# A change to a kernel

A Trainium2 kernel in Tile for eight cores. Each change is traced through the code before it is run; then its result is given, and at the end why.

## The inputs

From the reference program:

~~~python
D_MODEL = 1024
BATCH = 1
SEQ = 256
DEPTH = 1
CHUNK = 64
N_META = 16
CONV_CH = D_MODEL
CONV_WIDTH = 31
FOX_HEADS = 16
FOX_HEAD_DIM = 64
FOX_WIDTH = FOX_HEADS * FOX_HEAD_DIM
Q_BLOCK = 128
N_EXPERTS = 32
TOP_K = 4
D_EXPERT = D_MODEL
SWIGLU_ALPHA = 1.702
SWIGLU_LIMIT = 7.0
MOE_BLOCK = 256
RMS_EPS = 1e-5
LN_EPS = 1e-5
FORGET_BIAS_INIT = 3.0
OFF_GLU = 0
OFF_Q = OFF_GLU + 2 * CONV_CH
OFF_K = OFF_Q + FOX_WIDTH
OFF_V = OFF_K + FOX_WIDTH
OFF_F = OFF_V + FOX_WIDTH
OFF_GA = OFF_F + FOX_HEADS
OFF_GB = OFF_GA + D_MODEL
IN_COLS = OFF_GB + D_MODEL
kernel_name = 'hybrid_conv_fox_moe_streaming_block'
_drawn_inputs = setup_float32
def setup_float32(seed: int = 0) -> dict:
    key = jax.random.key(0)
    ks = jax.random.split(key, 24)
    f32 = jnp.float32
    nrm = lambda k, shape, s: jax.random.normal(k, shape, f32) * s
    b_in = nrm(ks[4], (DEPTH, IN_COLS), 0.02).at[:, OFF_F:OFF_GA].add(FORGET_BIAS_INIT)
    return {
        'x': nrm(ks[0], (BATCH, SEQ, D_MODEL), 1.0),
        'meta_tokens': nrm(ks[1], (N_META, D_MODEL), 1.0),
        'attn_norm_g': 1.0 + nrm(ks[2], (DEPTH, D_MODEL), 0.05),
        'w_in': nrm(ks[3], (DEPTH, D_MODEL, IN_COLS), D_MODEL ** -0.5),
        'b_in': b_in,
        'conv_w': nrm(ks[5], (DEPTH, CONV_WIDTH, CONV_CH), CONV_WIDTH ** -0.5),
        'conv_b': nrm(ks[6], (DEPTH, CONV_CH), 0.02),
        'conv_ln_g': 1.0 + nrm(ks[7], (DEPTH, CONV_CH), 0.05),
        'conv_ln_b': nrm(ks[8], (DEPTH, CONV_CH), 0.02),
        'w_conv_out': nrm(ks[9], (DEPTH, CONV_CH, D_MODEL), CONV_CH ** -0.5),
        'w_attn_out': nrm(ks[10], (DEPTH, FOX_WIDTH, D_MODEL), FOX_WIDTH ** -0.5),
        'w_mix_out': nrm(ks[11], (DEPTH, D_MODEL, D_MODEL), D_MODEL ** -0.5),
        'ffn_norm_g': 1.0 + nrm(ks[12], (DEPTH, D_MODEL), 0.05),
        'router_w': nrm(ks[13], (DEPTH, D_MODEL, N_EXPERTS), D_MODEL ** -0.5),
        'router_b': nrm(ks[14], (DEPTH, N_EXPERTS), 0.01),
        'w_gu': nrm(ks[15], (DEPTH, N_EXPERTS, D_MODEL, 2 * D_EXPERT), D_MODEL ** -0.5),
        'b_gu': nrm(ks[16], (DEPTH, N_EXPERTS, 2 * D_EXPERT), 0.01),
        'w_down': nrm(ks[17], (DEPTH, N_EXPERTS, D_EXPERT, D_MODEL), D_EXPERT ** -0.5),
        'b_down': nrm(ks[18], (DEPTH, N_EXPERTS, D_MODEL), 0.01),
        'final_norm_g': 1.0 + nrm(ks[19], (D_MODEL,), 0.05),
    }
def setup_float32(seed=0):
    import zlib
    import numpy as np
    out = dict(_drawn_inputs(seed))
    spreads = {}
    factors = {'b_gu': 8.0, 'b_down': 8.0}
    for name, (base, spread) in spreads.items():
        noise = np.random.default_rng([zlib.crc32(name.encode()), seed]).standard_normal(out[name].shape)
        drawn = base * np.exp(spread * noise) if base else spread * noise
        out[name] = __import__('jax').numpy.asarray(drawn.astype(out[name].dtype))
    for name, factor in factors.items():
        out[name] = (out[name] * factor).astype(out[name].dtype)
    return out
def setup_inputs():
    return {k: jnp.asarray(v).astype(jnp.bfloat16) for k, v in setup_float32(0).items()}
~~~

## The kernel

This version passes the check below. Parts that the changes do not touch are left out, as marked.

~~~python
import contextlib
import concourse.bass as bass
from concourse import mybir
BF = mybir.dt.bfloat16
F32 = mybir.dt.float32
OP = mybir.AluOpType
AF = mybir.ActivationFunctionType
AXL = mybir.AxisListType
GROUP = [list(range(8))]
AX = ("core_a", "core_b", "hbm")
CAP = 64
NE = 4
def input_shard_spec():
    return {
        "w_gu": (None, AX, None, None),
        "w_down": (None, AX, None, None),
        "b_gu": (None, AX, None),
        "b_down": (None, AX, None),
        "conv_w": (None, None, AX),
        "conv_b": (None, AX),
        "conv_ln_g": (None, AX),
        "conv_ln_b": (None, AX),
# ... lines 23 to 26 left out
def kernel(tc, ins, outs):
# ... lines 28 to 30 left out
    with es:
        const = es.enter_context(tc.tile_pool(name="const", bufs=1))
        wp = es.enter_context(tc.tile_pool(name="wp", bufs=8))
# ... lines 34 to 36 left out
        early = mid.enter_context(tc.tile_pool(name="early", bufs=1))
        xt = early.tile([128, 2, 1024], BF, name="xt")
        mt = early.tile([16, 1024], BF, name="mt")
        weights = [[wp.tile([128, 8, 1024], BF, name="wt") for _ in range(3)]]
# ... lines 41 to 44 left out
        rowa = early.tile([39, 128], BF, name="rowa")
        rowb = early.tile([10, 128], BF, name="rowb")
# ... lines 47 to 50 left out
        wf = early.tile([128, 8, 4], BF, name="wf")
        bf4 = early.tile([4, 1], BF, name="bf4")
        wgrp = {}
        chain = []
        DEPTH = 4
        def sload(out, in_, throttle=True):
            d = nc.sync.dma_start(out=out, in_=in_)
            if throttle and len(chain) >= DEPTH:
                tc.add_manual_dep(d.ins, chain[-DEPTH].ins.name, mybir.DependencyInfo(mybir.DependencyClass.Sync, mybir.DependencyReason.DATA), reason="dma depth")
            chain.append(d)
        def wcols(name, off, throttle=True):
            w = early.tile([128, 8, 128], BF, name="w_" + name, tag="wg", bufs=5)
            for hf in range(2):
                sload(w[:, 4 * hf:4 * hf + 4, :], win[:, 4 * hf:4 * hf + 4, bass.ds(sp_pid * 128 + off, 128)], throttle)
            wgrp[name] = w
# ... lines 66 to 75 left out
        wco = const.tile([128, 8, 128], BF, name="wco")
        wao = const.tile([128, 8, 128], BF, name="wao")
# ... lines 78 to 80 left out
        wmix = const.tile([128, 1024], BF, name="wmix")
# ... lines 82 to 85 left out
        xo = const.tile([128, 256], BF, name="xo")
        for c in range(4):
            smalls.append((xo[32 * c:32 * c + 32, :], ins["x"][0].rearrange("(t r) n -> t r n", t=2)[:, bass.ds(sp_pid * 16, 16), c * 256:c * 256 + 256]))
        fg = const.tile([128, 256], BF, name="fg")
        ng = const.tile([128, 256], BF, name="ng")
        rw = const.tile([128, 8, 32], BF, name="rw")
        rbb = const.tile([32, 32], BF, name="rbb")
        bgg = const.tile([8, NE, 128], BF, name="bgg")
        bgu = const.tile([8, NE, 128], BF, name="bgu")
        bdn = const.tile([NE, 1024], BF, name="bdn")
# ... lines 96 to 102 left out
        def wload(out, in_, throttle):
            sload(out, in_, throttle)
            if smalls and len(chain) % 2:
                o, i = smalls.pop(0)
                nc.sync.dma_start(out=o, in_=i)
        def load_expert(e, tiles, load, k0=0):
            for k in range(k0, 8):
                load(tiles[0][:, k, :], ins["w_gu"][0, e, k * 128:(k + 1) * 128, 0:1024])
            for k in range(8):
                load(tiles[1][:, k, :], ins["w_gu"][0, e, k * 128:(k + 1) * 128, 1024:2048])
            wdv = ins["w_down"][0, e].rearrange("(k p) c -> p k c", p=128)
            for c in range(4):
                for hf in range(2):
                    load(tiles[2][:, 2 * c + hf, :].rearrange("p (k n) -> p k n", k=4), wdv[:, 4 * hf:4 * hf + 4, c * 256:c * 256 + 256])
        for e in range(NE):
            if e > 0:
                weights.append([wp.tile([128, 8, 1024], BF, name="wt") for _ in range(3)])
            load_expert(e, weights[e], lambda o, i: wload(o, i, e < 3), 1 if e == 0 else 0)
        warm = const.tile([128, 2], F32, name="warm")
        nc.vector.memset(warm[:], 0.0)
        ident = const.tile([128, 128], BF, name="ident")
        gp.memset(ident[:], 1.0)
        gp.affine_select(out=ident[:], in_=ident[:], pattern=[[-1, 128]], compare_op=OP.is_equal, fill=0.0, base=0, channel_multiplier=1)
        onesf = const.tile([128, 128], F32, name="onesf")
        nc.vector.memset(onesf[:], 1.0)
        mhalf = const.tile([128, 3], F32, name="mhalf")
        nc.vector.memset(mhalf[:], -0.5)
        identf = const.tile([128, 128], F32, name="identf")
        gp.tensor_copy(identf[:], ident[:])
        cmask = const.tile([128, 128], BF, name="cmask")
        gp.memset(cmask[:], 0.0)
        gp.affine_select(out=cmask[:], in_=cmask[:], pattern=[[-1, 128]], compare_op=OP.is_ge, fill=-1.0e30, base=0, channel_multiplier=1)
        selh = early.tile([4, 2, 128], BF, name="selh")
        msk = early.tile([4, 2], F32, name="msk")
# ... lines 137 to 139 left out
        lnw = const.tile([128, 1], BF, name="lnw")
        gp.memset(lnw[:], 1.0 / 1024)
        ones4 = early.tile([4, 272], F32, name="ones4")
# ... lines 143 to 145 left out
        ps = mid.enter_context(tc.tile_pool(name="ps", bufs=2, space=bass.MemoryType.PSUM))
        BA, BB, BQ, BK, BV, BGA, BGB, CB, LG, LB = range(10)
        ET = mybir.EngineType
        order = tc.manual_schedule(engines={ET.PE, ET.Activation, ET.DVE})
        order.__enter__()
        V, A, T = nc.vector, nc.scalar, nc.tensor
        A.activation(warm[:, 0:1], warm[:, 1:2], AF.Exp)
        pra = ps.tile([128, 39], BF, name="tr")
        T.transpose(pra[:], rowa[:], ident[0:39, 0:39])
        cola = const.tile([128, 8], F32, name="cola")
        V.tensor_copy(cola[:], pra[:, 0:8])
        hcw = early.tile([128, 31], F32, name="hcw")
        V.tensor_scalar(out=hcw[:], in0=pra[:, 8:39], scalar1=0.5, scalar2=None, op0=OP.mult)
        diag = early.tile([128, 31, 128], BF, name="diag")
        def diags(a, b):
            for w in range(a, b):
                V.tensor_scalar(out=diag[:, w, :], in0=ident[:], scalar1=hcw[:, w:w + 1], scalar2=None, op0=OP.mult)
        ssq = early.tile([128, 3], F32, name="ssq")
        gp.memset(ssq[:], 1.0)
        sqj = early.tile([128, 1024], BF, name="sqj")
        sqk = early.tile([128, 1024], BF, name="sqk", tag="dg")
        xnT = early.tile([128, 8, 272], BF, name="xnT")
        diags(0, 10)
        A.activation(sqj[:], xt[:, 0, :], AF.Square, scale=1.0 / 32, accum_out=ssq[:, 0:1])
        for k in range(8):
            pt = ps.tile([128, 272], BF, name="tr" if k % 4 < 2 else "sc")
# ... lines 172 to 179 left out
        V.scalar_tensor_tensor(out=sqk[:], in0=xt[:, 1, :], scalar=1.0 / 1024, in1=xt[:, 1, :], op0=OP.mult, op1=OP.mult, accum_out=ssq[:, 1:2])
        A.activation(sqj[0:16, :], mt[:], AF.Square, scale=1.0 / 32, accum_out=ssq[0:16, 2:3])
        rst = early.tile([128, 3], F32, name="rst")
        V.tensor_scalar(out=ssq[:], in0=ssq[:], scalar1=1e-5, scalar2=None, op0=OP.add)
        gp.tensor_tensor(out=rst[:], in0=ssq[:], in1=mhalf[:, 0:3], op=OP.pow)
        rbc = early.tile([128, 272], F32, name="rbc")
        def mm8(name, lo=0):
            w = wgrp[name]
            p = ps.tile([128, 272], F32, name="mm")
            for k in range(8):
                T.matmul(p[:, 0:272 - lo], w[:, k, :], xnT[:, k, lo:272], start=(k == 0), stop=(k == 7))
            return p
        def scaled(name, p, lo=0):
            o = early.tile([128, 272], F32, name="o_" + name, tag="o", bufs=3)
            V.tensor_tensor(out=o[:, 0:272 - lo], in0=p[:, 0:272 - lo], in1=rbc[:, lo:272], op=OP.mult)
            return o
        pb = mm8("b")
        prow = ps.tile([128, 10], BF, name="tr")
        T.transpose(prow[:], rowb[:], ident[0:10, 0:10])
        diags(10, 14)
        colv = const.tile([128, 10], F32, name="colv")
        V.tensor_copy(colv[:], prow[:])
        half = const.tile([128, 10], F32, name="half")
        V.tensor_scalar(out=half[:], in0=colv[:], scalar1=0.5, scalar2=None, op0=OP.mult)
        dgr = early.tile([128, 272], F32, name="dgr")
        V.tensor_scalar(out=dgr[0:16, 0:16], in0=ident[0:16, 0:16], scalar1=rst[0:16, 2:3], scalar2=None, op0=OP.mult)
# ... lines 206 to 208 left out
        prb = ps.tile([128, 272], F32, name="tr")
# ... lines 210 to 214 left out
        sgb = early.tile([128, 272], F32, name="sgb")
        A.activation(sgb[:], ob[:], AF.Tanh, bias=half[:, BB:BB + 1], scale=0.5)
        oa = scaled("a", pa)
        V.tensor_scalar(out=oa[:], in0=oa[:], scalar1=colv[:, BA:BA + 1], scalar2=None, op0=OP.add)
        glu = early.tile([128, 286], BF, name="glu")
        gp.memset(glu[:, 0:14], 0.0)
        V.scalar_tensor_tensor(out=glu[:, 14:286], in0=sgb[:], scalar=1.0, in1=oa[:], op0=OP.add, op1=OP.mult)
        gp.tensor_copy(wf[:, :, 2:4], wf[:, :, 0:2])
        pf = ps.tile([128, 272], F32, name="mm")
        for k in range(8):
            T.matmul(pf[0:4, :], wf[:, k, :], xnT[:, k, :], start=(k == 0), stop=(k == 7))
        pc = ps.tile([128, 256], F32, name="acc")
# ... lines 227 to 229 left out
        bff = early.tile([4, 1], F32, name="bff")
        gp.tensor_copy(bff[:], bf4[:])
        zf = early.tile([4, 272], F32, name="zf")
        V.tensor_tensor(out=zf[:], in0=pf[0:4, :], in1=rbc[0:4, :], op=OP.mult)
        V.tensor_scalar(out=zf[:], in0=zf[:], scalar1=bff[:], scalar2=None, op0=OP.add)
        za = early.tile([4, 272], F32, name="za")
        A.activation(za[:], zf[:], AF.Abs)
        A.activation(za[:], za[:], AF.Exp, scale=-1.0)
        V.tensor_scalar(out=zf[:], in0=zf[:], scalar1=0.0, scalar2=None, op0=OP.min)
        A.activation(za[:], za[:], AF.Ln, bias=1.0)
        ub = early.tile([128, 256], BF, name="ub")
        V.tensor_scalar(out=ub[:], in0=pc[:], scalar1=colv[:, CB:CB + 1], scalar2=None, op0=OP.add)
        usq = early.tile([128, 256], BF, name="usq")
# ... lines 243 to 245 left out
        pst = ps.tile([128, 4], F32, name="tr")
# ... lines 247 to 250 left out
        stl = early.tile([128, 4], F32, name="stl")
        V.tensor_copy(stl[:], pst[:])
        stall = const.tile([128, 8, 4], F32, name="stall")
        with tc.collective(replica_groups=GROUP, shared_outs=[stall[:]], sems=1, stream="u") as cc:
            (r,) = cc.sems
            n = cc.remote_dma_broadcast_einops(stall[:], stl[:], remote_sem=r, repeat="R p f -> S p R f")
            cc.wait_inc(r, n, acquire=[stall[:]])
        ok = scaled("k", pk)
        u = early.tile([128, 256], F32, name="u")
        kT = early.tile([128, 272], BF, name="kT")
        V.tensor_scalar(out=kT[:], in0=ok[:], scalar1=colv[:, BK:BK + 1], scalar2=None, op0=OP.add)
        pq = mm8("q", lo=16)
        oq = scaled("q", pq, lo=16)
        qT = early.tile([128, 256], BF, name="qT")
        V.tensor_scalar(out=qT[:], in0=oq[:, 0:256], scalar1=colv[:, BQ:BQ + 1], scalar2=None, op0=OP.add)
        V.tensor_tensor(out=za[:], in0=za[:], in1=zf[:], op=OP.subtract)
        cum = zf
        V.tensor_tensor_scan(out=cum[:], data0=ones4[:], data1=za[:], initial=0.0, op0=OP.mult, op1=OP.add)
        chi = early.tile([4, 272], BF, name="chi")
        V.tensor_scalar(out=chi[:], in0=cum[:], scalar1=8.0, scalar2=None, op0=OP.mult)
        clo = za
        V.scalar_tensor_tensor(out=clo[:], in0=cum[:], scalar=8.0, in1=chi[:], op0=OP.mult, op1=OP.subtract)
        V.tensor_scalar(out=clo[:], in0=clo[:], scalar1=msk[:, 1:2], scalar2=None, op0=OP.mult)
        ck = early.tile([4, 272], BF, name="ck")
        V.scalar_tensor_tensor(out=ck[:], in0=chi[:], scalar=msk[:, 0:1], in1=clo[:], op0=OP.mult, op1=OP.add)
        V.tensor_scalar(out=u[:], in0=pc[:], scalar1=colv[:, CB:CB + 1], scalar2=None, op0=OP.add)
        mx = early.tile([128, 4], F32, name="mx")
        sm = early.tile([128, 4], F32, name="sm")
        pT_A = early.tile([128, 2, 256], BF, name="pT_A")
        pT_M = early.tile([16, 2, 256], BF, name="pT_M")
        pT_B = early.tile([128, 2, 128], BF, name="pT_B")
        sps, prs = [], []
        def scores(i):
            qt, h = i // 2, i % 2
            nk = 144 + 128 * qt
            sp = ps.tile([128, 272], F32, name="sc")
# ... lines 287 to 292 left out
            p = early.tile([128, 272], BF, name="P%d" % i)
            A.activation(p[:, 0:nk], sp[:, 0:nk], AF.Exp, bias=mx[:, i:i + 1], scale=0.125, accum_out=sm[:, i:i + 1])
            prs.append(p)
        def normalise(i):
            nk = 144 + 128 * (i // 2)
            p = prs[i]
            V.reciprocal(sm[:, i:i + 1], sm[:, i:i + 1])
            V.tensor_scalar(out=p[:, 0:nk], in0=p[:, 0:nk], scalar1=sm[:, i:i + 1], scalar2=None, op0=OP.mult)
# ... lines 301 to 303 left out
        for i, (lo, n) in enumerate(((0, 16), (16, 128), (144, 128))):
            pv = ps.tile([128, 272], F32, name="mm")
            for k in range(8):
                T.matmul(pv[0:n, 0:128], xnT[:, k, lo:lo + n], wgrp["v"][:, k, :], start=(k == 0), stop=(k == 7))
            v = early.tile([128, 128], BF, name="v%d" % i)
            A.mul(v[0:n, :], pv[0:n, 0:128], rst[0:n, (2, 0, 1)[i]:(2, 0, 1)[i] + 1])
            vt.append(v)
        st = early.tile([128, 4], F32, name="st")
        V.reduce_sum(st[:], stall[:].rearrange("p r s -> p s r"), axis=AXL.X)
        msq = early.tile([128, 2], F32, name="msq")
        V.tensor_tensor(out=msq[:], in0=st[:, 0:2], in1=st[:, 0:2], op=OP.mult)
        V.tensor_tensor(out=msq[:], in0=st[:, 2:4], in1=msq[:], op=OP.subtract)
        rn = early.tile([128, 4], F32, name="rn")
        V.tensor_scalar(out=msq[:], in0=msq[:], scalar1=0.0, scalar2=1e-5, op0=OP.max, op1=OP.add)
# ... lines 318 to 321 left out
        V.scalar_tensor_tensor(out=rn[:, 2:4], in0=st[:, 0:2], scalar=-1.0, in1=rn[:, 0:2], op0=OP.mult, op1=OP.mult)
        dg = early.tile([128, 4, 128], F32, name="dg")
# ... lines 324 to 326 left out
        tA = ps.tile([128, 2, 256], BF, name="tr")
        tM = ps.tile([16, 2, 256], BF, name="tr")
        tB = ps.tile([128, 2, 128], BF, name="mm")
        def ptrans(i):
            qt, h = i // 2, i % 2
            qs = slice(qt * 128, qt * 128 + 128)
            T.transpose(tM[:, h, qs], prs[i][:, 0:16], ident[:])
            T.transpose(tA[:, h, qs], prs[i][:, 16:144], ident[:])
            if qt == 1:
                T.transpose(tB[:, h, :], prs[i][:, 144:272], ident[:])
        ptrans(0)
        ptrans(1)
        plb = ps.tile([128, 2, 256], F32, name="acc")
# ... lines 340 to 342 left out
        V.tensor_tensor(out=u[:], in0=u[:], in1=plb[:, 0, :], op=OP.mult)
        V.tensor_tensor(out=u[:], in0=u[:], in1=plb[:, 1, :], op=OP.add)
        lth = early.tile([128, 256], F32, name="lth", tag="sgb")
        A.activation(lth[:], u[:], AF.Tanh, bias=half[:, LB:LB + 1], scale=half[:, LG:LG + 1])
        z = early.tile([128, 256], F32, name="z")
        V.tensor_scalar(out=z[:], in0=u[:], scalar1=colv[:, LG:LG + 1], scalar2=colv[:, LB:LB + 1], op0=OP.mult, op1=OP.add)
        sl = early.tile([128, 256], BF, name="sl")
        V.scalar_tensor_tensor(out=sl[:], in0=lth[:], scalar=1.0, in1=z[:], op0=OP.add, op1=OP.mult)
        sall = const.tile([128, 8, 256], BF, name="sall")
        aall = const.tile([128, 8, 256], BF, name="aall")
        def agc(dst, src, nm):
            with tc.collective(replica_groups=GROUP, shared_outs=[dst[:]], sems=1, stream=nm) as cc:
                (r,) = cc.sems
                n = cc.remote_dma_broadcast_einops(dst[:], src[:], remote_sem=r, repeat="R p f -> S p R f")
                cc.wait_inc(r, n, acquire=[dst[:]])
        agc(sall, sl, "s")
        ptrans(2)
# ... lines 360 to 363 left out
        po = ps.tile([128, 256], F32, name="acc")
# ... lines 365 to 369 left out
        at = early.tile([128, 256], BF, name="at")
        V.tensor_scalar(out=at[:], in0=po[:], scalar1=colv[:, BV:BV + 1], scalar2=None, op0=OP.add)
        agc(aall, at, "a")
        tg = []
        for i, nm in enumerate(("ga", "gb")):
            og = scaled(nm, mm8(nm, lo=16), lo=16)
            g = const.tile([128, 256], F32, name="t" + nm)
# ... lines 377 to 381 left out
        late = mid.enter_context(tc.tile_pool(name="late", bufs=1, reuse_waits="tile"))
        ps = mid.enter_context(tc.tile_pool(name="ps2", bufs=1, space=bass.MemoryType.PSUM, reuse_waits="tile"))
        ut = late.tile([128, 128], BF, name="ut")
        gp.memset(ut[:], 1.0)
        gp.affine_select(out=ut[:], in_=ut[:], pattern=[[1, 128]], compare_op=OP.is_gt, fill=0.0, base=0, channel_multiplier=-1)
        ones = late.tile([128, 128], BF, name="ones")
        gp.memset(ones[:], 1.0)
        iota = late.tile([128, CAP], F32, name="iota")
        gp.iota(iota[:], pattern=[[1, CAP]], base=1, channel_multiplier=0, allow_small_or_imprecise_dtypes=True)
        b4 = late.tile([128, 4, 32], F32, name="b4")
# ... lines 392 to 395 left out
        sum32 = late.tile([128, 2, 32], BF, name="sum32")
# ... lines 397 to 399 left out
        rwf = late.tile([128, 8, 32], F32, name="rwf")
        gp.tensor_copy(rwf[:], rw[:])
        pA = ps.tile([128, 256], F32, name="b0")
        for k in range(8):
            nc.tensor.matmul(pA[:], wco[:, k, :], sall[:, k, :], start=(k == 0), stop=(k == 7))
        m1 = late.tile([128, 256], F32, name="m1", tag="g")
        nc.vector.scalar_tensor_tensor(out=m1[:], in0=tg[0][:], scalar=1.0, in1=pA[:], op0=OP.add, op1=OP.mult)
        pB = ps.tile([128, 256], F32, name="b1")
        for k in range(8):
            nc.tensor.matmul(pB[:], wao[:, k, :], aall[:, k, :], start=(k == 0), stop=(k == 7))
        m2 = late.tile([128, 256], F32, name="m2", tag="uu")
        nc.vector.scalar_tensor_tensor(out=m2[:], in0=tg[1][:], scalar=1.0, in1=pB[:], op0=OP.add, op1=OP.mult)
        mg = late.tile([128, 256], BF, name="mg")
        nc.vector.scalar_tensor_tensor(out=mg[:], in0=m1[:], scalar=0.5, in1=m2[:], op0=OP.mult, op1=OP.add)
        def a2a(dst, srcs, stream):
            with tc.collective(replica_groups=GROUP, shared_outs=[dst[:]], sems=1, stream=stream) as cc:
                (r,) = cc.sems
                n = 0
                for t in range(2):
                    n += cc.remote_dma_broadcast_einops(dst[:, t, :], srcs[t][:], remote_sem=r, rearrange="R (S p) n -> S (R p) n", sizes={"S": 8})
                cc.wait_inc(r, n, acquire=[dst[:]])
        def ag(dst, src, stream):
            with tc.collective(replica_groups=GROUP, shared_outs=[dst[:]], sems=1, stream=stream) as cc:
                (r,) = cc.sems
                n = 0
                for c in range(4):
                    n += cc.remote_dma_broadcast_einops(dst[:, :, c, :], src[32 * c:32 * c + 32, :], remote_sem=r, repeat="R (t p) n -> S (R p) t n", sizes={"t": 2})
                cc.wait_inc(r, n, acquire=[dst[:]])
        def gather_sum(p, src):
            for t in range(2):
                for c in range(4):
                    nc.tensor.matmul(p[32 * c:32 * c + 32, :], sum32[:, t, :], src[:, t, c * 256:c * 256 + 256], start=False, stop=(t == 1), tile_position=(0, 32 * c), skip_group_check=True)
        def tok_rstd(src, tag):
            junk = late.tile([128, 256], BF, name="junk")
            sq = late.tile([128, 1], F32, name="sq" + tag)
            nc.scalar.activation(junk[:], src, AF.Square, scale=1.0 / 32, accum_out=sq[:])
            pr = ps.tile([128, 1], F32, name="b3")
            nc.tensor.matmul(pr[:], b4f, sq[:], start=True, stop=True)
            rs = late.tile([128, 1], F32, name="rs" + tag)
            nc.vector.tensor_scalar(out=sq[:], in0=pr[:], scalar1=1e-5, scalar2=None, op0=OP.add)
            gp.tensor_tensor(out=rs[:], in0=sq[:], in1=mhalf[:, 0:1], op=OP.pow)
            return rs
        mixps = []
        for t in range(2):
            mixp = late.tile([128, 1024], BF, name="mixp%d" % t)
            for hh in range(2):
                pm = ps.tile([128, 512], F32, name="b%d" % (4 + 2 * t + hh))
# ... lines 447 to 452 left out
        mixr = late.tile([128, 2, 1024], BF, name="mixr")
        a2a(mixr, mixps, "m")
        ph = ps.tile([128, 256], F32, name="b2")
        nc.tensor.matmul(ph[:], ident[:], xo[:], start=True, stop=False, skip_group_check=True)
        gather_sum(ph, mixr)
        rs = tok_rstd(ph[:], "h")
        h2f = late.tile([128, 256], F32, name="h2f")
        nc.vector.tensor_tensor(out=h2f[:], in0=ph[:], in1=fg[:], op=OP.mult)
        hn = late.tile([128, 256], BF, name="hn")
        nc.vector.tensor_scalar(out=hn[:], in0=h2f[:], scalar1=rs[:], scalar2=None, op0=OP.mult)
        hnall = late.tile([128, 2, 4, 256], BF, name="hnall")
        ag(hnall, hn, "h")
        h2 = late.tile([128, 256], F32, name="h2")
        nc.scalar.copy(h2[:], ph[:])
        pht = ps.tile([128, 2, 128], F32, name="b0")
        for hh in range(2):
            nc.tensor.transpose(pht[:, hh, :], h2f[:].rearrange("p (n h) -> p h n", h=2)[:, hh, :], identf[:])
        hT = late.tile([128, 2, 4, 32], F32, name="hT")
        nc.vector.tensor_copy(hT[:].rearrange("p a c b -> p (a c b)"), pht[:].rearrange("p a b -> p (a b)"))
        plg = ps.tile([32, 32], F32, name="b1")
# ... lines 473 to 475 left out
        lg = late.tile([32, 32], F32, name="lg")
        nc.vector.scalar_tensor_tensor(out=lg[:], in0=plg[:], scalar=rs[0:32, :], in1=rbb[:], op0=OP.mult, op1=OP.add)
        m8 = late.tile([32, 8], F32, name="m8")
        nc.vector.max(m8[:], lg[:])
        nm = late.tile([32, 1], F32, name="nm")
        nc.vector.tensor_scalar(out=nm[:], in0=m8[:, 0:1], scalar1=-1.0, scalar2=None, op0=OP.mult)
        ex = late.tile([32, 32], F32, name="ex")
        nc.scalar.activation(ex[:], lg[:], AF.Exp, bias=nm[:])
        gs = late.tile([32, 1], F32, name="gs")
        gt = late.tile([32, 32], F32, name="gt")
        nc.vector.scalar_tensor_tensor(out=gt[:], in0=lg[:], scalar=m8[:, 3:4], in1=ex[:], op0=OP.is_ge, op1=OP.mult, accum_out=gs[:])
        nc.vector.reciprocal(gs[:], gs[:])
        nc.vector.tensor_scalar(out=gt[:], in0=gt[:], scalar1=gs[:], scalar2=None, op0=OP.mult)
        gl = late.tile([128, 2, NE], F32, name="gl")
        with tc.collective(replica_groups=GROUP, shared_outs=[gl[:]], sems=1, stream="g") as cc:
            (r,) = cc.sems
            n = 0
            for t in range(2):
                n += cc.remote_dma_broadcast_einops(gl[:, t, :], gt[16 * t:16 * t + 16, :], remote_sem=r, rearrange="R p (S e) -> S (R p) e", sizes={"S": 8})
            cc.wait_inc(r, n, acquire=[gl[:]])
        order = tc.manual_schedule(engines={ET.PE, ET.Activation, ET.DVE})
        order.__enter__()
        mk = late.tile([128, 2, NE], BF, name="mk")
        V.tensor_scalar(out=mk[:], in0=gl[:], scalar1=0.0, scalar2=None, op0=OP.is_gt)
        pp = ps.tile([128, 3, NE], F32, name="b1")
        T.matmul(pp[:, 0, :], ut[:], mk[:, 0, :], start=True, stop=True)
# ... lines 502 to 505 left out
        pos = late.tile([128, 2, NE], F32, name="pos")
        V.scalar_tensor_tensor(out=pos[:], in0=pp[:, 0:2, :], scalar=1.0, in1=mk[:], op0=OP.add, op1=OP.mult)
        glb = late.tile([128, 2, NE], BF, name="glb")
        gp.tensor_copy(glb[:], gl[:])
        gh = late.tile([128, 2, NE], F32, name="gh")
        gp.tensor_scalar(out=gh[:], in0=gl[:], scalar1=0.5, scalar2=None, op0=OP.mult)
        def bc(ap, n):
            return ap.unsqueeze(3).to_broadcast([128, 2, n, CAP])
        def one_hot(S, es, eng):
            n = len(es)
            eng.tensor_tensor(out=S[:], in0=iota[:].unsqueeze(1).unsqueeze(1).to_broadcast([128, 2, n, CAP]), in1=bc(pos[:, :, es[0]:es[0] + n], n), op=OP.is_equal)
        def gather(S, n, xe, banks):
            per = 2 if n > 1 else 8
            for kk in range(8 // per):
                pgx = ps.tile([128, per, n * CAP], F32, name=banks[kk])
                for j in range(per):
                    k = kk * per + j
                    for t in range(2):
                        T.matmul(pgx[:, j, :], hnall[:, t, k // 2, (k % 2) * 128:(k % 2) * 128 + 128], S[:, t].rearrange("p e c -> p (e c)"), start=(t == 0), stop=(t == 1))
                if kk % 2 == 0:
                    V.tensor_copy(xe[kk][:], pgx[:])
                else:
                    A.copy(xe[kk][:], pgx[:])
        def combine_matrix(GT, S, es, eng, bank, s0=0):
            n = len(es)
            G2 = late.tile([128, 2, n, 2, CAP], BF, name="G2")
            for d in range(2):
                eng.tensor_tensor(out=G2[:, :, :, d, :], in0=S[:, :, es[0] - s0:es[0] - s0 + n, :], in1=bc(gh[:, :, es[0]:es[0] + n], n), op=OP.mult)
            pgt = ps.tile([2 * CAP, 2, n, 128], BF, name=bank)
            for t in range(2):
                for i in range(n):
                    T.transpose(pgt[:, t, i, :], G2[:, t, i].rearrange("p d c -> p (d c)"), ident[:])
            A.copy(GT[:, :, 0:n, :], pgt[:])
        pbt = ps.tile([128, 2, NE, 8], BF, name="b0")
# ... lines 540 to 542 left out
        bT = late.tile([128, 2, NE, 8], F32, name="bT")
        A.copy(bT[:], pbt[:])
        S = late.tile([128, 2, NE, CAP], BF, name="S")
        one_hot(S, range(NE), V)
        xe = [late.tile([128, 2, NE * CAP], BF, name="xe%d" % kk) for kk in range(4)]
        gather(S, NE, xe, ["b4", "b5", "b6", "b7"])
        mcnt = late.tile([1, 1], F32, name="mcnt")
        V.reduce_max(mcnt[:], pp[0:1, 2, :], axis=AXL.X)
        over = late.tile([1, 1], mybir.dt.int32, name="over")
        V.tensor_scalar(out=over[:], in0=mcnt[:], scalar1=float(CAP), scalar2=None, op0=OP.is_gt)
        def up_half(e, w, x, bank, mid=None):
            p = ps.tile([128, 8, CAP], F32, name=bank)
            for k in range(8):
                for j in range(8):
                    T.matmul(p[:, j, :], w[:, k, j * 128:j * 128 + 128], x(k), start=(k == 0 and j == 0), stop=(k == 7), skip_group_check=True)
                if mid and k == 3:
                    mid()
            return p
        def biased(p, gu, e, name):
            o = late.tile([128, 8, CAP], BF, name=name)
            V.tensor_tensor(out=o[:], in0=p[:], in1=bT[:, gu, e, :].unsqueeze(2).to_broadcast([128, 8, CAP]), op=OP.add)
            return o
        def act_gate(pg, e):
            g = biased(pg, 0, e, "g")
            V.tensor_scalar(out=g[:], in0=g[:], scalar1=7.0, scalar2=None, op0=OP.min)
            tt = late.tile([128, 8, CAP], BF, name="tt")
            A.activation(tt[:], g[:], AF.Tanh, scale=0.851)
            h = late.tile([128, 8, CAP], BF, name="h", bufs=2)
            V.scalar_tensor_tensor(out=h[:], in0=tt[:], scalar=1.0, in1=g[:], op0=OP.add, op1=OP.mult)
            return h
        def act_up(pu, h, e):
            uu = biased(pu, 1, e, "uu")
            V.tensor_scalar(out=uu[:], in0=uu[:], scalar1=7.0, scalar2=-7.0, op0=OP.min, op1=OP.max)
            act = late.tile([128, 8, CAP], BF, name="act", bufs=3)
            V.scalar_tensor_tensor(out=act[:], in0=uu[:], scalar=1.0, in1=h[:], op0=OP.add, op1=OP.mult)
            return act
        def down(pyc, act, wd, c, ks):
            for k in ks:
                d = k % 2
                T.matmul(pyc[CAP * d:CAP * d + CAP, :], act[:, k, :], wd[:, 2 * c + k // 4, (k % 4) * 256:(k % 4) * 256 + 256], start=(k < 2), stop=(k >= 6), skip_group_check=True)
        def down_all(act, wd, tag, banks):
            ys = []
            for hh in range(2):
                py = ps.tile([2 * CAP, 2, 256], F32, name=banks[hh])
                for c in range(2):
                    down(py[:, c, :], act, wd, 2 * hh + c, range(8))
                y = late.tile([2 * CAP, 512], BF, name="y%s%d" % (tag, hh))
                A.copy(y[:], py[:].rearrange("p a b -> p (a b)"))
                ys.append(y)
            return ys
        def xs(e):
            return lambda k: xe[k // 2][:, k % 2, e * CAP:e * CAP + CAP]
        def down_pair(act2, wd2, banks):
            ys = []
            for hh in range(2):
                py = ps.tile([2 * CAP, 2, 256], F32, name=banks[hh])
                for c in range(2):
                    for k in range(8):
                        for d in range(2):
                            T.matmul(py[CAP * d:CAP * d + CAP, c, :], act2[d][:, k, :], wd2[d][:, 2 * (2 * hh + c) + k // 4, (k % 4) * 256:(k % 4) * 256 + 256], start=(k == 0), stop=(k == 7), skip_group_check=True)
                y = late.tile([2 * CAP, 512], BF, name="yp%d" % hh)
                A.copy(y[:], py[:].rearrange("p a b -> p (a b)"))
                ys.append(y)
            return ys
        GT = late.tile([2 * CAP, 2, 2, 128], BF, name="GT")
        GP = late.tile([2 * CAP, 2, 128], BF, name="GP")
        accs = {}
        def combine(t, e, GTv, ys):
            for hh in range(2):
                if (t, hh) not in accs:
                    accs[t, hh] = ps.tile([128, 512], F32, name=("b6", "b7", "b0", "b1")[2 * t + hh])
                    T.matmul(accs[t, hh][:], glT[:, t, :], bdn[:, hh * 512:hh * 512 + 512], start=True, stop=False, skip_group_check=True)
                T.matmul(accs[t, hh][:], GTv, ys[hh][:], start=False, stop=False, skip_group_check=True)
# ... lines 616 to 619 left out
        Gp = late.tile([128, 2, 2, CAP], BF, name="Gp")
        gp.tensor_tensor(out=Gp[:], in0=S[:, :, 0:2, :], in1=bc(gh[:, :, 0:2], 2), op=OP.mult)
        pgp = ps.tile([2 * CAP, 2, 128], BF, name="b7")
# ... lines 623 to 626 left out
        pgl = ps.tile([NE, 2, 128], BF, name="b7")
        for t in range(2):
            T.transpose(pgl[:, t, :], glb[:, t, :], ident[:])
        glT = late.tile([NE, 2, 128], BF, name="glT")
# ... lines 631 to 635 left out
        def middle():
            y2 = down_all(act2, weights[2][2], "2", ["b4", "b5"])
            combine(1, 0, GP[:, 1, :], yp)
            for t in range(2):
                combine(t, 2, GT[:, t, 0, :], y2)
        h3 = act_gate(up_half(3, weights[3][0], xs(3), "b2", middle), 3)
        wx = [wp.tile([128, 8, 1024], BF, name="wt") for _ in range(3)]
        bx = [w[0:1].rearrange("p k c -> p (k c)") for w in (wco, wao)]
        pe = late.tile([128, 2, 1], F32, name="pe")
        ge = late.tile([128, 2, 1], F32, name="ge")
        Sx = late.tile([128, 2, CAP], BF, name="Sx")
        Gx = late.tile([128, 2, CAP], BF, name="Gx")
        GTx = late.tile([CAP, 2, 128], BF, name="GTx")
        xx = late.tile([128, 8, CAP], BF, name="xx")
        ax = late.tile([128, 8, CAP], BF, name="ax")
        gx = late.tile([CAP, 512], BF, name="gx", tag="g")
        tx = late.tile([CAP, 512], BF, name="tx", tag="tt")
        ux = late.tile([CAP, 512], BF, name="ux", tag="uu")
        yx = late.tile([CAP, 1024], BF, name="yx", tag="mixp0")
        bk = [ps.tile([128, 512], F32, name="b%d" % i) for i in (2, 4, 5)]
        flag = nc.values_load(over[0:1, 0:1], min_val=0, max_val=1)
        with tc.If(flag > 0):
            with tc.For_i(0, NE) as e:
# ... lines 659 to 666 left out
                with tc.For_i(0, 3):
# ... lines 668 to 670 left out
                    for t in range(2):
                        T.matmul(bk[2][0:CAP, t * 128:t * 128 + 128], Gx[:, t, :], ident[:], start=True, stop=True)
                    A.copy(GTx[:].rearrange("p t n -> p (t n)"), bk[2][0:CAP, 0:256])
                    for k in range(8):
                        for t in range(2):
                            T.matmul(bk[0][:, k * CAP:k * CAP + CAP], hnall[:, t, k // 2, (k % 2) * 128:(k % 2) * 128 + 128], Sx[:, t, :], start=(t == 0), stop=(t == 1))
                    A.copy(xx[:].rearrange("p k c -> p (k c)"), bk[0][:, 0:8 * CAP])
                    for n in range(2):
                        ns = slice(n * 512, n * 512 + 512)
                        for i in range(2):
                            T.matmul(bk[i][0:CAP, :], ones[0:1, 0:CAP], bx[i][:, ns], start=True, stop=False)
                            for k in range(8):
                                T.matmul(bk[i][0:CAP, :], xx[:, k, :], wx[i][:, k, ns], start=False, stop=(k == 7))
# ... lines 684 to 691 left out
                    for n in range(2):
                        for k in range(8):
                            T.matmul(bk[n][0:CAP, :], ax[:, k, :], wx[2][:, k, n * 512:n * 512 + 512], start=(k == 0), stop=(k == 7))
                        A.copy(yx[:, n * 512:n * 512 + 512], bk[n][0:CAP, :])
                    for t in range(2):
                        for hh in range(2):
                            T.matmul(accs[t, hh][:], GTx[:, t, :], yx[:, hh * 512:hh * 512 + 512], start=False, stop=False, skip_group_check=True)
        e = NE - 1
        act3 = act_up(up_half(e, weights[e][1], xs(e), "b3"), h3, e)
        pz = ps.tile([128, 256], F32, name="b2")
        T.matmul(pz[:], identf[:], h2[:], start=True, stop=False, skip_group_check=True)
        moeps = []
        def combine_chunk(c, y):
            mo = late.tile([128, 2, 256], BF, name="moep%d" % c)
            for t in range(2):
                av = accs[t, c // 2][:, (c % 2) * 256:(c % 2) * 256 + 256]
                T.matmul(av, GT[:, t, 1, :], y[:], start=False, stop=True, skip_group_check=True)
                if t == 0:
                    V.tensor_copy(mo[:, t, :], av)
                else:
                    A.copy(mo[:, t, :], av)
            moeps.append(mo)
        ylast = None
        for c in range(4):
            py = ps.tile([2 * CAP, 256], F32, name="b%d" % (4 + c % 2))
            down(py[:], act3, weights[e][2], c, range(4))
            if ylast is not None:
                combine_chunk(c - 1, ylast)
            down(py[:], act3, weights[e][2], c, range(4, 8))
            ylast = late.tile([2 * CAP, 256], BF, name="ysl%d" % c)
            A.copy(ylast[:], py[:])
        combine_chunk(3, ylast)
        moer = late.tile([128, 2, 1024], BF, name="moer", tag="mixr")
        with tc.collective(replica_groups=GROUP, shared_outs=[moer[:]], sems=1, stream="m2") as cc:
            (r,) = cc.sems
            n = 0
            for c in range(4):
                n += cc.remote_dma_broadcast_einops(moer[:, :, c * 256:c * 256 + 256], moeps[c][:], remote_sem=r, rearrange="R (S p) t n -> S (R p) t n", sizes={"S": 8})
            cc.wait_inc(r, n, acquire=[moer[:]])
        gather_sum(pz, moer)
        yo = late.tile([128, 256], BF, name="yo")
        V.tensor_tensor(out=yo[:], in0=pz[:], in1=ng[:], op=OP.mult)
        yall = late.tile([128, 2, 4, 256], BF, name="yall", tag="hnall")
        ag(yall, yo, "y")
        rs = tok_rstd(pz[:], "y")
        rsa = late.tile([128, 2], F32, name="rsa")
        with tc.collective(replica_groups=GROUP, shared_outs=[rsa[:]], sems=1, stream="z") as cc:
            (r,) = cc.sems
            n = cc.remote_dma_broadcast_einops(rsa[:], rs[0:32, :], remote_sem=r, repeat="R (t p) f -> S (R p) (t f)", sizes={"t": 2})
            cc.wait_inc(r, n, acquire=[rsa[:]])
        for t in range(2):
            yt = late.tile([128, 1024], BF, name="yt%d" % t, tag="mixp%d" % t)
            V.tensor_scalar(out=yt[:], in0=yall[:, t, :, :].rearrange("p c n -> p (c n)"), scalar1=rsa[:, t:t + 1], scalar2=None, op0=OP.mult)
            (nc.sync if t == 0 else nc.scalar).dma_start(out=out[0, t * 128:t * 128 + 128, :], in_=yt[:])
# ... lines 746 to 748 left out
~~~

## The check

Each version is built for the chip and then run in the instruction-level simulator with its race detector on. The run must end, and the outputs must be finite and agree with the reference within bounds. A version can fail by a data race, a semaphore race, a deadlock, NaN or inf, wrong values, a read of memory that it has not written, or a refusal by the build. The simulator fills memory that was never written with NaN and refuses most reads of bytes that still belong to an earlier tile. Tile gives a tile its slot at its first write; tiles of one tag take their slots in the order in which the code first writes them, while other ready work may be reordered; a deadlock over slots is found when the kernel is built. The race detector takes semaphore waits and drains, with what follows from them, as order. Queue order serves between TensorE's matmuls and transposes, except in the row-tile case below; on another engine it does not order a compute instruction's write after an earlier compute instruction's read, whatever the distance. It also counts as data races, when nothing orders them, two engines on one PSUM bank and 32-partition quadrant, reads included; two matmuls from different row tiles of one tiling mode into one bank and quadrant; and two Pool instructions in which different Q7 cores both read or both write the same 16 partitions, the cores being counted from each operand's start partition. A wait on an engine's compute instruction covers its earlier compute instructions. Most reads of SBUF or PSUM bytes last written under another tensor's name are refused, padding included.

## Change 1, to the kernel above

~~~diff
--- before.py
+++ after.py
@@ -108,8 +108,14 @@
         def load_expert(e, tiles, load, k0=0):
             for k in range(k0, 8):
                 load(tiles[0][:, k, :], ins["w_gu"][0, e, k * 128:(k + 1) * 128, 0:1024])
-            for k in range(8):
-                load(tiles[1][:, k, :], ins["w_gu"][0, e, k * 128:(k + 1) * 128, 1024:2048])
+            if e < NE - 1:
+                for k in range(8):
+                    load(tiles[1][:, k, :], ins["w_gu"][0, e, k * 128:(k + 1) * 128, 1024:2048])
+            else:
+                wuv = ins["w_gu"][0, e, :, 1024:2048].rearrange("(k p) c -> p k c", p=128)
+                for q in range(4):
+                    for hf in range(2):
+                        load(tiles[1][:, 2 * q + hf, :].rearrange("p (k n) -> p k n", k=4), wuv[:, 4 * hf:4 * hf + 4, q * 256:q * 256 + 256])
             wdv = ins["w_down"][0, e].rearrange("(k p) c -> p k c", p=128)
             for c in range(4):
                 for hf in range(2):
@@ -419,12 +425,10 @@
                     n += cc.remote_dma_broadcast_einops(dst[:, t, :], srcs[t][:], remote_sem=r, rearrange="R (S p) n -> S (R p) n", sizes={"S": 8})
                 cc.wait_inc(r, n, acquire=[dst[:]])
         def ag(dst, src, stream):
-            with tc.collective(replica_groups=GROUP, shared_outs=[dst[:]], sems=1, stream=stream) as cc:
+            with tc.collective(replica_groups=GROUP, shared_outs=[dst], sems=1, stream=stream) as cc:
                 (r,) = cc.sems
-                n = 0
-                for c in range(4):
-                    n += cc.remote_dma_broadcast_einops(dst[:, :, c, :], src[32 * c:32 * c + 32, :], remote_sem=r, repeat="R (t p) n -> S (R p) t n", sizes={"t": 2})
-                cc.wait_inc(r, n, acquire=[dst[:]])
+                n = cc.remote_dma_broadcast_einops(dst, src, remote_sem=r, repeat="R (c t p) n -> S (R p) c t n", sizes={"t": 2, "p": 16})
+                cc.wait_inc(r, n, acquire=[dst])
         def gather_sum(p, src):
             for t in range(2):
                 for c in range(4):
@@ -460,8 +464,8 @@
         nc.vector.tensor_tensor(out=h2f[:], in0=ph[:], in1=fg[:], op=OP.mult)
         hn = late.tile([128, 256], BF, name="hn")
         nc.vector.tensor_scalar(out=hn[:], in0=h2f[:], scalar1=rs[:], scalar2=None, op0=OP.mult)
-        hnall = late.tile([128, 2, 4, 256], BF, name="hnall")
-        ag(hnall, hn, "h")
+        hnall = late.tile([128, 4, 2, 256], BF, name="hnall")
+        ag(hnall[:], hn[:], "h")
         h2 = late.tile([128, 256], F32, name="h2")
         nc.scalar.copy(h2[:], ph[:])
         pht = ps.tile([128, 2, 128], F32, name="b0")
@@ -489,9 +493,7 @@
         gl = late.tile([128, 2, NE], F32, name="gl")
         with tc.collective(replica_groups=GROUP, shared_outs=[gl[:]], sems=1, stream="g") as cc:
             (r,) = cc.sems
-            n = 0
-            for t in range(2):
-                n += cc.remote_dma_broadcast_einops(gl[:, t, :], gt[16 * t:16 * t + 16, :], remote_sem=r, rearrange="R p (S e) -> S (R p) e", sizes={"S": 8})
+            n = cc.remote_dma_broadcast_einops(gl[:], gt[:], remote_sem=r, rearrange="R (t p) (S e) -> S (R p) t e", sizes={"t": 2, "S": 8})
             cc.wait_inc(r, n, acquire=[gl[:]])
         order = tc.manual_schedule(engines={ET.PE, ET.Activation, ET.DVE})
         order.__enter__()
@@ -521,7 +523,7 @@
                 for j in range(per):
                     k = kk * per + j
                     for t in range(2):
-                        T.matmul(pgx[:, j, :], hnall[:, t, k // 2, (k % 2) * 128:(k % 2) * 128 + 128], S[:, t].rearrange("p e c -> p (e c)"), start=(t == 0), stop=(t == 1))
+                        T.matmul(pgx[:, j, :], hnall[:, k // 2, t, (k % 2) * 128:(k % 2) * 128 + 128], S[:, t].rearrange("p e c -> p (e c)"), start=(t == 0), stop=(t == 1))
                 if kk % 2 == 0:
                     V.tensor_copy(xe[kk][:], pgx[:])
                 else:
@@ -673,7 +675,7 @@
                     A.copy(GTx[:].rearrange("p t n -> p (t n)"), bk[2][0:CAP, 0:256])
                     for k in range(8):
                         for t in range(2):
-                            T.matmul(bk[0][:, k * CAP:k * CAP + CAP], hnall[:, t, k // 2, (k % 2) * 128:(k % 2) * 128 + 128], Sx[:, t, :], start=(t == 0), stop=(t == 1))
+                            T.matmul(bk[0][:, k * CAP:k * CAP + CAP], hnall[:, k // 2, t, (k % 2) * 128:(k % 2) * 128 + 128], Sx[:, t, :], start=(t == 0), stop=(t == 1))
                     A.copy(xx[:].rearrange("p k c -> p (k c)"), bk[0][:, 0:8 * CAP])
                     for n in range(2):
                         ns = slice(n * 512, n * 512 + 512)
@@ -697,10 +699,22 @@
                         for hh in range(2):
                             T.matmul(accs[t, hh][:], GTx[:, t, :], yx[:, hh * 512:hh * 512 + 512], start=False, stop=False, skip_group_check=True)
         e = NE - 1
-        act3 = act_up(up_half(e, weights[e][1], xs(e), "b3"), h3, e)
-        pz = ps.tile([128, 256], F32, name="b2")
-        T.matmul(pz[:], identf[:], h2[:], start=True, stop=False, skip_group_check=True)
-        moeps = []
+        act3 = late.tile([128, 8, CAP], BF, name="act", bufs=3)
+        wu, x3 = weights[e][1], xs(e)
+        sqv = late.tile([128, 2], F32, name="sqv")
+        A.activation(sqv[:, 0:1], warm[:, 1:2], AF.Sqrt)
+        for q in range(4):
+            pu = ps.tile([128, 2, CAP], F32, name=("b3", "b4", "b5", "b3")[q])
+            for k in range(8):
+                for j in range(2):
+                    T.matmul(pu[:, j, :], wu[:, 2 * q + k // 4, (k % 4) * 256 + j * 128:(k % 4) * 256 + j * 128 + 128], x3(k), start=(k == 0 and j == 0), stop=(k == 7), skip_group_check=True)
+            uq = late.tile([128, 2, CAP], BF, name="uq", bufs=2)
+            V.tensor_tensor(out=uq[:], in0=pu[:], in1=bT[:, 1, e, 2 * q:2 * q + 2].unsqueeze(2).to_broadcast([128, 2, CAP]), op=OP.add)
+            V.tensor_scalar(out=uq[:], in0=uq[:], scalar1=7.0, scalar2=-7.0, op0=OP.min, op1=OP.max)
+            V.scalar_tensor_tensor(out=act3[:, 2 * q:2 * q + 2, :], in0=uq[:], scalar=1.0, in1=h3[:, 2 * q:2 * q + 2, :], op0=OP.add, op1=OP.mult)
+            if q == 1:
+                pz = ps.tile([128, 256], F32, name="b2")
+                T.matmul(pz[:], identf[:], h2[:], start=True, stop=False, skip_group_check=True)
         def combine_chunk(c, y):
             mo = late.tile([128, 2, 256], BF, name="moep%d" % c)
             for t in range(2):
@@ -710,38 +724,54 @@
                     V.tensor_copy(mo[:, t, :], av)
                 else:
                     A.copy(mo[:, t, :], av)
-            moeps.append(mo)
-        ylast = None
+            return mo
+        ylast, moeps = None, []
         for c in range(4):
             py = ps.tile([2 * CAP, 256], F32, name="b%d" % (4 + c % 2))
             down(py[:], act3, weights[e][2], c, range(4))
             if ylast is not None:
-                combine_chunk(c - 1, ylast)
+                moeps.append(combine_chunk(c - 1, ylast))
             down(py[:], act3, weights[e][2], c, range(4, 8))
             ylast = late.tile([2 * CAP, 256], BF, name="ysl%d" % c)
             A.copy(ylast[:], py[:])
-        combine_chunk(3, ylast)
-        moer = late.tile([128, 2, 1024], BF, name="moer", tag="mixr")
-        with tc.collective(replica_groups=GROUP, shared_outs=[moer[:]], sems=1, stream="m2") as cc:
-            (r,) = cc.sems
-            n = 0
-            for c in range(4):
-                n += cc.remote_dma_broadcast_einops(moer[:, :, c * 256:c * 256 + 256], moeps[c][:], remote_sem=r, rearrange="R (S p) t n -> S (R p) t n", sizes={"S": 8})
-            cc.wait_inc(r, n, acquire=[moer[:]])
-        gather_sum(pz, moer)
-        yo = late.tile([128, 256], BF, name="yo")
-        V.tensor_tensor(out=yo[:], in0=pz[:], in1=ng[:], op=OP.mult)
-        yall = late.tile([128, 2, 4, 256], BF, name="yall", tag="hnall")
-        ag(yall, yo, "y")
-        rs = tok_rstd(pz[:], "y")
-        rsa = late.tile([128, 2], F32, name="rsa")
-        with tc.collective(replica_groups=GROUP, shared_outs=[rsa[:]], sems=1, stream="z") as cc:
-            (r,) = cc.sems
-            n = cc.remote_dma_broadcast_einops(rsa[:], rs[0:32, :], remote_sem=r, repeat="R (t p) f -> S (R p) (t f)", sizes={"t": 2})
-            cc.wait_inc(r, n, acquire=[rsa[:]])
+        parts = ((0, 3), (3, 4))
+        moer = [late.tile([128, c1 - c0, 2, 256], BF, name="moer%d" % i, tag=("mixr", "hT")[i]) for i, (c0, c1) in enumerate(parts)]
+        yall = [late.tile([128, c1 - c0, 2, 258], BF, name="yall%d" % i, tag=("hnall", "S")[i]) for i, (c0, c1) in enumerate(parts)]
+        ysq = late.tile([128, 258], BF, name="ysq")
+        acc = ysq[:].bitcast(F32)[:, 128:129]
+        def exchange(i):
+            c0, c1 = parts[i]
+            with tc.collective(replica_groups=GROUP, shared_outs=[moer[i][:]], sems=1, stream="m2%d" % i) as cc:
+                (r,) = cc.sems
+                n = 0
+                for c in range(c0, c1):
+                    n += cc.remote_dma_broadcast_einops(moer[i][:, c - c0], moeps[c][:], remote_sem=r, rearrange="R (S p) t n -> S (R p) t n", sizes={"S": 8})
+                cc.wait_inc(r, n, acquire=[moer[i][:]])
+        def finish(i):
+            c0, c1 = parts[i]
+            for t in range(2):
+                for c in range(c0, c1):
+                    T.matmul(pz[32 * c:32 * c + 32, :], sum32[:, t, :], moer[i][:, c - c0, t, :], start=False, stop=(t == 1), tile_position=(0, 32 * c), skip_group_check=True)
+            rows = slice(32 * c0, 32 * c1)
+            junk = late.tile([128, 256], BF, name="junk")
+            A.activation(junk[rows, :], pz[rows, :], AF.Square, scale=1.0 / 32, accum_out=acc[rows, :])
+            V.tensor_tensor(out=ysq[rows, 0:256], in0=pz[rows, :], in1=ng[rows, :], op=OP.mult)
+            ag(yall[i][:], ysq[rows, :], "y%d" % i)
+        exchange(0)
+        moeps.append(combine_chunk(3, ylast))
+        exchange(1)
+        finish(0)
+        ssq = [y[:].rearrange("p c t n -> p t c n").bitcast(F32)[:, :, :, 128] for y in yall]
+        finish(1)
+        V.reduce_sum(sqv[:], ssq[0], axis=AXL.X)
+        V.tensor_scalar(out=sqv[:], in0=sqv[:], scalar1=1e-5, scalar2=None, op0=OP.add)
+        V.tensor_tensor(out=sqv[:], in0=sqv[:], in1=ssq[1][:, :, 0], op=OP.add)
+        A.activation(sqv[:], sqv[:], AF.Sqrt)
+        V.reciprocal(sqv[:], sqv[:])
         for t in range(2):
             yt = late.tile([128, 1024], BF, name="yt%d" % t, tag="mixp%d" % t)
-            V.tensor_scalar(out=yt[:], in0=yall[:, t, :, :].rearrange("p c n -> p (c n)"), scalar1=rsa[:, t:t + 1], scalar2=None, op0=OP.mult)
-            (nc.sync if t == 0 else nc.scalar).dma_start(out=out[0, t * 128:t * 128 + 128, :], in_=yt[:])
+            for i, (c0, c1) in enumerate(parts):
+                V.tensor_scalar(out=yt[:, c0 * 256:c1 * 256].rearrange("p (c n) -> p c n", n=256), in0=yall[i][:, :, t, 0:256], scalar1=sqv[:, t:t + 1], scalar2=None, op0=OP.mult)
+                (nc.sync if t == 0 else nc.scalar).dma_start(out=out[0, t * 128:t * 128 + 128, c0 * 256:c1 * 256], in_=yt[:, c0 * 256:c1 * 256])
         order.__exit__(None, None, None)
         mid.close()
~~~

### Trace

1. The hunks, in order.
 - `load_expert`: for e = 3, `tiles[1]` is loaded in column blocks instead of row blocks (`wp` tag `wt`).
 - `ag`: four broadcasts become one, and the layout becomes `c t` instead of `t c`.
 - `hnall` becomes [128,4,2,256].
 - `gl` is sent with one broadcast instead of two.
 - Two `hnall` matmul reads swap indices.
 - Expert 3's up half is split into four quarters `pu` in b3, b4, b5, b3, with `uq`, `act3` and a Sqrt into `sqv`. `pz` (b2) starts after quarter 1.
 - The tail is split into parts (0,3) and (3,4): `moer` in tags mixr/hT, `yall` in hnall/S, `ysq` with an F32 column, streams m20, m21, y0, y1. `rsa` and the final `tok_rstd` are gone.

2. Does the new weight layout agree with its reader? For q=0, hf=0, slot 0 holds contraction blocks k=0..3, columns 1024..1279, block k at k*256. For q=3, hf=1, slot 7 holds k=4..7, columns 1792..2047. The read is `wu[:, 2 * q + k // 4, (k % 4) * 256 + j * 128 ...]`. At q=2, k=5, j=1 it takes slot 5, offset 384: block 5, columns 1024+512+128. That is output block 2q+j = 5. Bias `2 * q:2 * q + 2` and `h3[:, 2 * q:2 * q + 2, :]` take the same blocks. There are still eight loads, so the `chain` and `smalls` parity are unchanged. Experts 0..2 keep the old form, which `up_half` reads.

3. PSUM in the up quarters. `start=(k == 0 and j == 0)` clears the bank's bits. The j=1 matmul at k=0 then finds its columns clear and overwrites, as the Trainium skill's PSUM page states for a matmul without `first_mm`. All later ones add. Each `pu` is its own tile in its own bank: b3 (q=0), b4 after `bk[1]`, b5 after `bk[2]`, b3 again. The `bk` tiles are last used in the `If`. At q=3 the b3 tile waits for the VectorE read of q=0, already queued. `py` c=0 takes b4 after q=1, and c=1 takes b5 after q=2. No cycle: every release needs only earlier instructions in each engine's order.

4. `act3` uses tag `act`, bufs=3, as the fourth tile, taking act0's slot as before. `uq` has two slots; q=2 reuses q=0's, whose last reader is the third VectorE operation of q=0. Tile adds the wait. All 8 blocks of `act3` are written before `down` reads them.

5. Is `pz` intact? `bk[0]` held b2 earlier and ends with the `If`. The start=True matmul writes all 256 columns of four quadrants, setting the bits. `pu` never uses b2, so its `start` cannot clear them. `finish` adds to rows 32c with col tiles (0,32c) and a full contraction, so there is only one row tile.

6. `ag` rows. Old: row 32c + 16t + p, because each 32-row slice was `(t p)`. New: `(c t p)` with t=2, p=16 gives the same row. c resolves to 4 for `hn`, 3 for rows 0..95, 1 for rows 96..127. The destination is [128,4,2,256] or [128,c,2,258]. Readers use `hnall[:, k // 2, t, ...]`; k=5 gives c=2, second half: correct. Does a later dim stepping partitions misaddress? The DMA page warns of that for hand-shaped SBUF patterns. Here c and t on the source merge into one uniform step of 16 partitions, and the destination's c and t merge likewise, the form the `t` split already had in the old call. How the builder lowers it is not printed; nothing shows a fault.

7. `gl`: `"R (t p) (S e) -> S (R p) t e"` takes row 16t+p, columns 4S..4S+3, into partition 16R+p, slot [t,e]. The old two calls did the same.

8. Tail order. When the loop ends, `moeps` has entries 0,1,2, appended at c=1,2,3. `exchange(0)` uses exactly those. `combine_chunk(3, ylast)` appends index 3, then `exchange(1)` uses it. The c=3 matmul and copies on `accs[t,1]` follow those of c=2 on the same tiles, so Tile orders them. Cross-core: every core sends m20 before anything that needs it, and m21's payload needs no m20 result. y0 and y1 follow in the same order everywhere. No cycle of waits.

9. Shared slots. `moer1` is 1*2*256*2 = 1024 bytes against `hT` 2*4*32*4 = 1024. `moer0` is 3072 against 4096. `yall0` is 3096 against 4096. `yall1` is 1032 against `S` 1024, growing the slot slightly. `hT` was last read by the router matmuls, `S` by the one-hot products, `hnall` in the `If`. Peers write remotely into these, but `shared_outs` names them, so the collective's readiness follows the release, as it did for the old `yall` in tag `hnall`. Space growth is about half a KiB (`uq`, `ysq`) against the removed `yo` and small columns: small.

10. `ysq`: 258 bf16 elements are 129 F32. `acc` is F32 element 128, bytes 512..515, i.e. bf16 256 and 257. ScalarE writes those for `rows` and VectorE writes 0:256, so all 258 columns of the rows are written before the broadcast. Rows 0:96 and 96:128 are disjoint, so `finish(1)` does not overwrite what y0 sends. Both engines read `pz`, one bank; Tile serialises same-bank pairs within a tensor. The start partitions are 0 and 96.

11. View of the gathered sums: `y[:].rearrange("p c t n -> p t c n").bitcast(F32)[:, :, :, 128]`. Steps are t: 258 bf16 = 129 F32, c: 516 = 258 F32, all whole. `ssq[0]` is [128,2,3]; `reduce_sum` gives [128,2]. `ssq[1][:, :, 0]` is [128,2]. The view is built before y1's data arrives, but its read is issued after `finish(1)`.

12. The transferred bits: is the raw low half of an F32, sent as bf16, harmful? About one in 256 such halves has a bf16 exponent of all ones. The copy has equal dtypes on both ends and so moves bytes; no arithmetic engine reads columns 256:258 as bf16, since the final scaling reads `0:256`. Only a finiteness check on the DMA itself could object; no printed line shows one. This remains the main risk.

13. Mathematics: scale 1/32 squared gives 1/1024 of each chunk's squares. Three chunks, plus 1e-5, plus the fourth, then Sqrt and reciprocal: the norm of token t*128+16R+p, on partition 16R+p. The first Sqrt reads `warm` column 1, memset to 0, and writes `sqv` column 0; `reduce_sum` overwrites both columns, ordered by Tile. The Trainium skill warns about `Rsqrt` accuracy; plain Sqrt is used, measured within 58 ULP over [1,2).

14. Output: i=0 writes columns 0..767 from [128,3,256], i=1 writes 768..1023; each DMA reads only its own written columns. Both `yt` tags are the old ones.

15. Weighing: no race, slot cycle or wrong index was found. The riskiest new access is the F32 sum carried in `ysq` columns 256:258, closed by `acc = ysq[:].bitcast(F32)[:, 128:129]` and the matching F32 view of `yall`. A NaN-pattern check in transit is the residual doubt. The forecast is a pass.

Verdict before the run: it passes the check (chance of passing: 73 in 100).

### Result

The version produced NaN or inf.

~~~text
concourse.bass_interp.WorkerFailure: Worker process crashed during simulation: 4 (exit code 1), 7 (exit code 1)
Worker 4 raised bass_rust.NonfiniteError: ysq_1871 has 1 nan elements, 0.0040374677002583985%
(The other workers' errors are in this exception's `raised`, and on stderr.)
~~~

## Trying a fix

Step 12 names this fault. One NaN at 0.0040374677% means 24768 elements, 96 rows by 258 columns: the first part's `ysq` source, read as bf16 in worker 4. Bitcast halves of `acc` are not bf16 numbers; a rounded value and its remainder are, in both parts.

~~~diff
--- before.py
+++ after.py
@@ -739,5 +739,6 @@
         yall = [late.tile([128, c1 - c0, 2, 258], BF, name="yall%d" % i, tag=("hnall", "S")[i]) for i, (c0, c1) in enumerate(parts)]
         ysq = late.tile([128, 258], BF, name="ysq")
-        acc = ysq[:].bitcast(F32)[:, 128:129]
+        acc = late.tile([128, 1], F32, name="yacc")
+        sq4 = late.tile([128, 2, 2], F32, name="sq4")
         def exchange(i):
             c0, c1 = parts[i]
@@ -757,4 +758,6 @@
             A.activation(junk[rows, :], pz[rows, :], AF.Square, scale=1.0 / 32, accum_out=acc[rows, :])
             V.tensor_tensor(out=ysq[rows, 0:256], in0=pz[rows, :], in1=ng[rows, :], op=OP.mult)
+            V.tensor_copy(ysq[rows, 256:257], acc[rows, :])
+            V.tensor_tensor(out=ysq[rows, 257:258], in0=acc[rows, :], in1=ysq[rows, 256:257], op=OP.subtract)
             ag(yall[i][:], ysq[rows, :], "y%d" % i)
         exchange(0)
@@ -762,9 +765,10 @@
         exchange(1)
         finish(0)
-        ssq = [y[:].rearrange("p c t n -> p t c n").bitcast(F32)[:, :, :, 128] for y in yall]
+        ssq = [y[:].rearrange("p c t n -> p t n c")[:, :, 256:258, :] for y in yall]
         finish(1)
-        V.reduce_sum(sqv[:], ssq[0], axis=AXL.X)
+        V.reduce_sum(sq4[:], ssq[0], axis=AXL.X)
+        V.tensor_tensor(out=sq4[:], in0=sq4[:], in1=ssq[1][:, :, :, 0], op=OP.add)
+        V.reduce_sum(sqv[:], sq4[:], axis=AXL.X)
         V.tensor_scalar(out=sqv[:], in0=sqv[:], scalar1=1e-5, scalar2=None, op0=OP.add)
-        V.tensor_tensor(out=sqv[:], in0=sqv[:], in1=ssq[1][:, :, 0], op=OP.add)
         A.activation(sqv[:], sqv[:], AF.Sqrt)
         V.reciprocal(sqv[:], sqv[:])
~~~

Both sent columns now hold finite bf16 numbers whose sum keeps about sixteen bits of each chunk's square sum, ample for the norm. The three chunks reduce into a [128,2,2] tile, the fourth is added, then the two pieces. Broadcast shapes and counts stay. New risks are two tiny F32 tiles in the `late` pool, a reduction over a four-dimensional view, and a later fault in the tail that the NaN hid. These weigh little. Chance of passing: 83 in 100.

The patched version passed the check.

The run confirms that sending the sum as two bf16 numbers closes the fault and that no second one shows; it was not run on a chip. "Bitcast halves of `acc` are not bf16 numbers" is too wide: the upper half is an ordinary bf16 number, and only the low half has arbitrary bits. The patch cures the fault and adds no wait between cores. It gives up the exact F32 sum and adds VectorE work.

## Why change 1 failed

Every value of the source of a broadcast with `repeat=` or `rearrange=`, the forms used here, must be finite when it is read in the source's dtype. This rule is drawn from the message and from the patch that passed; the check itself says only that NaN or inf fails a version. Before the change, the bf16 products `yo` and the F32 norm factor `rs` travelled in separate broadcasts, each in its own dtype.

On a chip only the checker objects: equal-dtype copies move bytes, and arithmetic reads only `0:256` as bf16. Not run there.

The trace in hindsight. Step 12 went wrong. It had the mechanism and the rate, "About one in 256 such halves has a bf16 exponent of all ones", and it called this the main risk, but it set the risk aside with "Only a finiteness check on the DMA itself could object; no printed line shows one". The check lists NaN or inf as a failure in its own right, beside its demand that the outputs be finite.

The step also never multiplied the rate. There are 128 rows on each of eight cores, 1024 low halves, so about four bad patterns are expected in a run. Under such a check a failure was nearly certain, not the residual doubt that step 15 made of it. The source `ysq[rows, :]` spans all 258 columns, so the half is sent as bf16.

The patched version changes only how the sum of squares is sent and added up, and it passed, so the check found no second fault.

To carry over. When a change packs an F32 value into a bf16 tile and sends the whole tile as bf16, read its low half as bf16 and count the words: about one in 256 is NaN or inf, and this simulator rejects it in the source of a broadcast with `repeat=` or `rearrange=`. Sending the value as a rounded bf16 number and its bf16 remainder keeps every element finite, at the price of some precision.
